# A change to a kernel

A Trainium2 kernel in Tile. Each change is traced through the code before it is run; then its result is given, and at the end why.

## The inputs

From the reference program:

~~~python
D_MODEL = 1024
BATCH = 1
SEQ = 512
DEPTH = 2
SSM_GROUP = 16
N_GROUPS = D_MODEL // SSM_GROUP
SSM_STATE = 64
N_HEADS = 16
HEAD_DIM = D_MODEL // N_HEADS
ATTN_DIM = N_HEADS * HEAD_DIM
D_FF = 4 * D_MODEL
Q_BLOCK = 128
N_A_LAYERS = DEPTH // 2
N_B_LAYERS = DEPTH - N_A_LAYERS
RMS_EPS = 1e-6
DT_MIN = 1e-3
DT_MAX = 1e-1
DEPTH_2 = 1
MEM_LEN = 256
DIFF_HEADS = 8
DIFF_HEAD_DIM = 64
DIFF_V_DIM = 2 * DIFF_HEAD_DIM
DIFF_QK_WIDTH = DIFF_HEADS * 2 * DIFF_HEAD_DIM
DIFF_WIDTH = DIFF_HEADS * DIFF_V_DIM
CONV_WIDTH = D_MODEL
CONV_K = 3
MEM_HEADS = 4
MEM_HEAD_DIM = 256
MEM_WIDTH = MEM_HEADS * MEM_HEAD_DIM
N_BRANCH = 3
D_FF_2 = 4 * D_MODEL
NORM_EPS = 1e-6
MASK_VALUE = -1e30
SPLIT_SIZES = (DIFF_QK_WIDTH, DIFF_QK_WIDTH, DIFF_WIDTH, 3 * CONV_WIDTH, MEM_WIDTH, N_BRANCH * D_MODEL)
SPLIT_POINTS = tuple(int(v) for v in np.cumsum(SPLIT_SIZES)[:-1])
PROJ_WIDTH = int(sum(SPLIT_SIZES))
_drawn_inputs = setup_inputs
def setup_inputs(seed=0):
    out = dict(first_inputs(seed))
    for name, value in second_inputs(seed + 1).items():
        if name != "x":
            out[name + "_2"] = value
    return out
def setup_inputs(seed=0):
    import zlib
    import numpy as np
    out = dict(_drawn_inputs(seed))
    spreads = {}
    factors = {'ssm_a_re': 64.0,
     'norm_mem_g_2': 8.0,
     'q_norm_g_2': 6.577,
     'k_norm_g_2': 6.163,
     'lam_k1_2': 2.997,
     'lam_q2_2': 24.141,
     'lam_k2_2': 64.0,
     'subln_g_2': 11.855,
     'mq_norm_g_2': 8.0,
     'mk_norm_g_2': 8.0,
     'norm_mlp_g_2': 3.802}
    for name, (base, spread) in spreads.items():
        noise = np.random.default_rng([zlib.crc32(name.encode()), seed]).standard_normal(out[name].shape)
        drawn = base * np.exp(spread * noise) if base else spread * noise
        out[name] = __import__('jax').numpy.asarray(drawn.astype(out[name].dtype))
    for name, factor in factors.items():
        out[name] = (out[name] * factor).astype(out[name].dtype)
    return out
~~~

## The kernel

This version passes the check below. Parts that the changes do not touch are left out, as marked.

~~~python
import math
from contextlib import ExitStack
import numpy as np
import concourse.bass as bass
import concourse.tile as tile
from concourse import mybir
F32 = mybir.dt.float32
F32R = mybir.dt.float32r
I32 = mybir.dt.int32
AF = mybir.ActivationFunctionType
ALU = mybir.AluOpType
AX = mybir.AxisListType
P = 128
S = 512
D = 1024
M = 256
EPS = 1e-6
NEG = -1e30
MAGIC = 12582912.0
LAM_INIT = 0.8 - 0.6 * math.exp(-0.3 * 0)
AHEAD = 2
UBUFS = 10
SQ = (0, 1, 2, 3)
WH = (3, 5, 7)
WO = (4, 6, 8)
NT = (1, 2, 3, 5, 7)
NF = (1, 2, 5)
NM = (2, 3, 4)
PAIR = "pair"
FG = 2
EA = ("a11", "s1", "a12")
SW = ("woo",)
N0 = (-16, -11, -10, -9, -8, -7, -6, -6, -4, -4, -3, -1)
N1 = (-10, -7, -6, -5, -4, -4, -3, -3, -2, -2, -1, 0)
LEAD = (N0, N1)
WB = 16
ME = ("PE", "Activation")
TB = 75 - WB
WE = {"1": 1, "2": 0, "3": 1, "4": 1, "a11": 0, "s1": 0, "a12": 0, "s2": 0, "a22": 0, "s4": 0, "s3": 0}
PAIRED = (0, 4, 1, 5, 2, 6, 3, 7)
EM = 0
VX = (0, 0)
DF = (1,)
WL = (1, 1)
FILL = (9, 0, 2, 0, 1, 1, 0, 0, 2, 3, 0, 1, 1, 0, 1, 1, 0, 0, 0, 0, 2, 0, 1, 1, 0, 0, 0, 0, 0, 1, 0, 0, 2, 0, 1, 1, 0, 0, 1, 0, 0, 0, 0, 0, 6, 0, 2, 2, 0, 2, 6, 5, 1, 3)
MULT, ADD, SUB, MAX, MIN = ALU.mult, ALU.add, ALU.subtract, ALU.max, ALU.min
C_MSK, C_SH, C_SF, C_LT, C_HM, C_END = 0, 128, 176, 224, 230, 246
GAINS = ("mlp0", "mlp1", "kv", "mix1", "fin", "mix2", "mlp2", "mem")
G_OFF = {n: 8 * i for i, n in enumerate(GAINS)}
O_QN, O_KN, O_SUB, O_MQ, O_MK, O_BG, O_CW, O_BF, O_END = 64, 65, 66, 67, 69, 71, 95, 119, 120
def const_pack():
    c = np.zeros((P, C_END), np.float32)
    r = np.arange(P)
    c[:, C_MSK:C_MSK + 128] = np.where(r[None, :] > r[:, None], NEG, 0.0)
    for h in range(2):
        c[64 * h:64 * h + 64, C_SH + 16 + h] = 1.0
    c[:, C_SF + 16] = 1.0
    k = (r % 64) // 16
    c[:, C_LT + 0] = k == 2
    c[:, C_LT + 1] = k == 3
    c[:, C_LT + 2] = k < 2
    c[:, C_LT + 3] = -1.0 * (k == 0)
    c[:, C_LT + 4] = -1.0 * (k == 1)
    c[:, C_LT + 5] = k > 1
    for h in range(16):
        c[:, C_HM + h] = r % 16 == h
    return c
def bc_pack():
    b = np.zeros((64, 2, 8, 128), np.float32)
    for m in range(8):
        for o in (0, 32):
            b[o + 2 * m, 0, m, 0:64] = 1.0
            b[o + 2 * m + 1, 0, m, 64:128] = 1.0
            b[o + m, 1, m, :] = 1.0
    return b
def layout(**a):
    o = {}
    f = lambda k: np.asarray(a[k])
    c = np.ascontiguousarray
    o["cst"] = const_pack()
    o["idb"] = np.concatenate([np.eye(P), np.kron(np.eye(8), np.ones((16, 16)))], axis=1).astype(np.float32)
    o["bcs"] = bc_pack()
    x = f("x")[0]
    o["xT"] = c(x.T.reshape(8, P, S).transpose(1, 0, 2))
    o["xU"] = c(x.reshape(64, 8, 64, 16)[:, ::-1].transpose(1, 3, 2, 0).reshape(P, 64, 64))
    o["memT"] = c(f("mem_2")[0].T.reshape(8, P, M).transpose(1, 0, 2))
    def pair(v):
        return v.reshape((32, 2, 64) + v.shape[2:]).transpose(
            (1, 2, 0) + tuple(range(3, 1 + v.ndim))).reshape((P, 32) + v.shape[2:])
    pa = np.empty((P, 3, 32), np.float32)
    pa[:, 0] = pair(np.broadcast_to(f("ssm_log_dt")[0][:, None], (64, 64)))
    pa[:, 1] = pair(f("ssm_a_re")[0])
    pa[:, 2] = pair(f("ssm_a_im")[0])
    o["spA"] = pa
    o["spB"] = np.stack([pair(f("ssm_b_re")[0]), pair(f("ssm_b_im")[0])], axis=1)
    o["spC"] = np.stack([pair(f("ssm_c_re")[0].transpose(0, 2, 1)),
                         pair(f("ssm_c_im")[0].transpose(0, 2, 1))], axis=1)
    gd = np.zeros((P, 2, 64), np.float32)
    gd[:16, 0] = f("mix_norm")[0].reshape(64, 16).T
    gd[:16, 1] = f("ssm_d")[0].reshape(64, 16).T
    o["gd"] = gd
    gb = f("mix_norm")[0].reshape(32, 2, 16).transpose(1, 0, 2)
    o["gB"] = c(np.repeat(gb, 64, axis=0))
    col = lambda v: v.reshape(-1, P).T
    pc = np.zeros((P, O_END), np.float32)
    for n, v in zip(GAINS, (f("mlp_norm")[0], f("mlp_norm")[1], f("kv_norm"), f("mix_norm")[1], f("final_norm"),
                            f("norm_mix_g_2")[0], f("norm_mlp_g_2")[0], f("norm_mem_g_2")[0])):
        pc[:, G_OFF[n]:G_OFF[n] + 8] = col(v)
    pc[:, O_QN] = np.tile(f("q_norm_g_2")[0], 2)
    pc[:, O_KN] = np.tile(f("k_norm_g_2")[0], 2)
    pc[:, O_SUB] = f("subln_g_2")[0]
    pc[:, O_MQ:O_MQ + 2] = col(f("mq_norm_g_2")[0])
    pc[:, O_MK:O_MK + 2] = col(f("mk_norm_g_2")[0])
    pc[:, O_BG:O_BG + 24] = col(f("b_gate_2")[0])
    for i in range(3):
        pc[:, O_CW + 8 * i:O_CW + 8 * i + 8] = col(f("conv_w_2")[0][i])
    pc[:, O_BF] = np.tile(f("b_f"), 8)
# ... lines 118 to 120 left out
    def stat(w):
        kk, n = w.shape
        return c(w.reshape(kk // D, 8, P, n // P, P).transpose(3, 0, 2, 1, 4))
    def mov(w):
        return c(w.reshape(4, 2, P, 2, S).transpose(3, 0, 2, 1, 4))
    wg = f("ssm_w_glu")[0].reshape(4, 8, 2, 16, 2 * D).transpose(0, 2, 1, 3, 4).reshape(D, 2 * D)
    o["glu"] = stat(wg)
    for l in range(2):
        o[f"w1_{l}"] = stat(f("mlp_w1")[l])
        o[f"w2_{l}"] = stat(f("mlp_w2")[l])
    o["w1_2"] = stat(f("w_mlp_in_2")[0])
    o["w2_2"] = stat(f("w_mlp_out_2")[0])
# ... lines 133 to 135 left out
    o["wf"] = stat(np.tile(kvf[:, 2 * D:], (1, 8)))
# ... lines 137 to 149 left out
class Ctx:
    def __init__(self, nc, tc, a):
        self.nc, self.tc, self.a = nc, tc, a
        self.es, self.pe_ = ExitStack(), ExitStack()
        self.cp = self.pool(self.es, "cp", 1)
        self.wp = self.pool(self.es, "wp", 2)
        self.sm = self.pool(self.es, "sm", 2)
        self.zp = self.pool(self.es, "zp", 16)
        self.pm = self.pool(self.es, "pm", 2, space=bass.MemoryType.PSUM)
        self.tp = self.pa = None
        self.due = []
        self.rest = nc.vector
        self.n = 0
    def pool(self, es, n, b, **k):
        return es.enter_context(self.tc.tile_pool(name=n, bufs=b, **k))
    def close(self):
        self.pe_.close()
        self.es.close()
    def nm(self, s):
        self.n += 1
        return f"{s}_{self.n}"
    def t(self, s="t", dt=F32):
        return self.tp.tile([P, S], dt, tag="t", name=self.nm(s), bufs=TB - UBUFS)
    def u(self, s="u", dt=F32):
        return self.tp.tile([P, S], dt, tag="u", name=self.nm(s), bufs=UBUFS)
    def x(self, s, dt=F32R):
        return self.zp.tile([P, S], dt, tag="z", name=self.nm(s))
    def ps(self, s="ps"):
        return self.pa.tile([P, S], F32, tag="at", name=self.nm(s))
    def psum(self, bufs, banks=0):
        self.pe_.close()
        self.pa = self.pool(self.pe_, "pa", bufs, space=bass.MemoryType.PSUM, reuse_waits="tile")
        if banks:
            t = [self.pa.tile([P, S], F32, tag=f"bank{i}", name=self.nm("bank"), bufs=1) for i in range(5)]
            self.bank = [(t[2 * i], t[2 * i + 1], t[4][:, 256 * i:256 * i + 256]) for i in range(2)]
    def acc(self, s="acc"):
        return self.pm.tile([P, S], F32, tag="acc", name=self.nm(s))
    def macc(self, s="macc"):
        return self.pq.tile([P, S], F32, tag="mem", name=self.nm(s))
    def load_consts(self):
        nc = self.nc
        self.cst = self.cp.tile([P, C_END], F32, name="cst")
        d = self.cp.tile([P, 256], F32, name="idb")
        nc.sync.dma_start(d, self.a["idb"])
        self.ident, self.blk = d[:, 0:128], d[:, 128:256]
        self.ones = self.cp.tile([P, 128], F32, name="ones")
        nc.vector.memset(self.ones, 1.0)
        self.pc = self.cp.tile([P, O_END], F32, name="pcol")
        self.cr = self.cp.tile([P, 256 + C_LT - C_SH], F32R, name="cstr")
        self.ident_r, self.mask_r, self.sel = self.cr[:, 0:128], self.cr[:, 128:256], self.cr[:, 256:]
    def load_more(self):
        nc = self.nc
        nc.sync.dma_start(self.cst, self.a["cst"])
        nc.scalar.copy(self.ident_r, self.ident)
        nc.scalar.copy(self.mask_r, self.cst[:, C_MSK:C_MSK + 128])
        nc.scalar.copy(self.sel, self.cst[:, C_SH:C_LT])
    def gain(self, n):
        return self.pc[:, G_OFF[n]:G_OFF[n] + 8]
# ... lines 208 to 220 left out
    def rsqrt(self, out, ms, pool, shape):
        y = pool.tile(shape, F32, name=self.nm("rq_y"), tag=f"rq_y{shape[1]}")
        p = pool.tile(shape, F32, name=self.nm("rq_p"), tag=f"rq_p{shape[1]}")
        self.newton(out, ms, y, p)
    def exp(self, out, x, pool, shape):
        v = self.nc.vector
        w = shape[1]
        mk = lambda n, dt=F32: pool.tile(shape, dt, name=self.nm(n), tag=f"{n}{w}")
        k, r, acc, xc, sc = mk("ek"), mk("er"), mk("ea"), mk("ex"), mk("es", I32)
# ... lines 230 to 239 left out
    def hilo(self, src, hi, lo):
        self.nc.scalar.copy(hi, src)
        self.nc.vector.tensor_tensor(lo, src, hi.bitcast(F32), SUB)
    def raw(self, ap):
        w = self.wp.tile([P, 8, 128], F32, tag="wraw", name=self.nm("wraw"), bufs=4)
        self.nc.sync.dma_start(w.rearrange("p a b -> p (a b)"), ap.rearrange("p a b -> p (a b)"))
        return w
    def plan(self):
        o = [("glu", (m + d, 0), None) for m in range(8) for d in (8, 0)]
        two = lambda n, m0, c=0: o.extend((n, ((m, c), (m + 1, c)), PAIR) for m in range(m0, m0 + 8, 2))
        def mlp(n):
            for c in range(4):
                o.extend((f"w1_{n}", (8 * c + m, 0), None) for m in PAIRED)
                two(f"w2_{n}", 0, c)
        mlp(0)
        v = lambda n, half, g: o.extend((n, (half, kp), g) for kp in range(4))
# ... lines 256 to 283 left out
        self.order, self.used, self.now, self.ready, self.steps, self.at = o, 0, 0, {}, [], []
        t = 0
        for i, (name, idx, x) in enumerate(o):
            self.at.append(t)
            if x == PAIR:
                self.steps.extend((t + d, i, f) for d, f in zip(LEAD[o[i - 1][2] == PAIR], self.combine(i, name, idx)))
                t += 7
            else:
                d = 4 * AHEAD
                for b, y in ((1, 4), (2, 5)):
                    if i >= b and o[i - b][2] == PAIR and (b == 1 or o[i - 1][2] != PAIR):
                        d = y
                self.steps.append((t - d, i, lambda i=i, name=name, idx=idx, x=x: self.parts(i, name, idx, x)))
# ... lines 297 to 299 left out
    def parts(self, i, name, idx, gain):
        ap = self.a[name][idx]
        w = self.raw(ap)
        if gain is not None:
            sh = list(ap.shape)
            o = sh[1] * idx[1]
            f = w.rearrange("p a b -> p (a b)").rearrange("p (a b) -> p a b", a=sh[1])
            g = self.gain(gain)[:, o:o + sh[1]] if sh[1] < 8 else self.gain(gain)
            self.nc.gpsimd.tensor_tensor(f, f, g.unsqueeze(2).to_broadcast(sh), MULT)
        hl = [self.narrow(w[:, 4 * j:4 * j + 4], self.rest) for j in range(2)]
        self.ready[i] = tuple([x[j] for x in hl] for j in range(2))
    def narrow(self, w, e):
        hi, lo = (self.hp.tile([P, S], F32R, tag="w", name=self.nm(n), bufs=WB) for n in ("whi", "wlo"))
        x, y = (t.rearrange("p (a b) -> p a b", b=128) for t in (hi, lo))
        self.nc.scalar.copy(x, w)
        e.tensor_tensor(y, w, x.bitcast(F32), SUB)
        return hi, lo
    def combine(self, i, name, idx):
# ... lines 318 to 320 left out
        def load():
            for o in range(2):
                ap = self.a[name][idx[o]]
                if name[:2] == "w2":
                    for k in range(2):
                        q[o + 1, k + 1] = self.t("pw")
                        self.nc.sync.dma_start(q[o + 1, k + 1], ap[:, 4 * k:4 * k + 4].rearrange("p a b -> p (a b)"))
                else:
                    w = self.raw(ap).rearrange("p a b -> p (a b)")
                    q[o + 1, 1], q[o + 1, 2] = w[:, 0:S], w[:, S:2 * S]
        def parts(n, key):
            def do():
                hi, lo = r[n] = [self.hp.tile([P, S], F32R, tag="w", name=self.nm(n), bufs=WB) for n in ("whi", "wlo")]
                self.nc.scalar.copy(hi, q[key])
                W[n].tensor_tensor(lo, q[key], hi.bitcast(F32), SUB)
            return do
        def sub(n, out, x, y, op=SUB):
            def do():
                if out not in q:
                    q[out] = self.u("ws")
                W[n].tensor_tensor(q[out], q[x], q[y], op)
            return do
        W = {n: (v, g_)[x] for n, x in WE.items()}
# ... lines 344 to 346 left out
    def supply(self, t):
        self.now = max(self.now, t)
        while self.steps and self.steps[-1][0] <= self.now:
            self.steps.pop()[2]()
    def weights(self, key):
        assert self.order[self.used] == key, (self.order[self.used], key)
        self.supply(self.at[self.used])
        self.used += 1
        return self.ready.pop(self.used - 1) if key[2] != PAIR else self.ready[self.used - 1]
    def later(self, n, fn):
        self.due.append([n, fn])
    def tick(self):
        now = []
        for d in self.due:
            d[0] -= 1
            if d[0] <= 0:
                now.append(d)
        self.due = [d for d in self.due if d[0] > 0]
        for d in now:
            d[1]()
    def flush(self):
        while self.due:
            self.tick()
    def group(self, name, idx, xs, fold=None, p=None):
        p, run = self.begin(name, idx, xs, fold, p)
        run(0, 8 * len(idx))
        return p
    def begin(self, name, idx, xs, fold=None, p=None):
        pe = self.nc.tensor
        self.tick()
        p = self.acc() if p is None else p
        last = 8 * len(idx) - 1
        w = {}
        def run(k0, k1):
            for i in range(k0, k1):
                if i // 8 not in w:
                    w[i // 8] = self.weights((name, idx[i // 8], fold))
                hi, lo = w[i // 8]
                k = i % 8
                if k and k % 2 == 0:
                    self.supply(self.now + 1)
                xh, xl = xs[0][i], xs[1][i]
                c = slice(128 * (k % 4), 128 * (k % 4) + 128)
                wh, wl = hi[k // 4][:, c], lo[k // 4][:, c]
                pe.matmul(p, wh, xh, start=i == 0, stop=False)
                pe.matmul(p, wh, xl, start=False, stop=False)
                pe.matmul(p, wl, xh, start=False, stop=i == last)
        return p, run
    def tokens(self, name, xs, half, fold=None, each=None):
        pe = self.nc.tensor
        acc = [self.ps("acv") for _ in range(4)]
# ... lines 398 to 412 left out
    def pair(self, name, idx, B, h1, h2, add, early=False):
        self.tick()
        w = self.weights((name, idx, PAIR))
        L, H = slice(0, 256), slice(256, 512)
        X, Y, Z, V = self.ps("sx")[:, L], self.ps("sy")[:, L], self.ps("sz")[:, L], self.acc("sv")[:, L]
        o = {11: h1[:, L], 12: h1[:, H], 21: h2[:, L], 22: h2[:, H]}
        seen = set()
        prods = {"a11": (X, 11, True, (11,)), "s1": (Y, "t1", True, (22,)), "a12": (Z, 21, True, (11,)),
                 "s2": (X, "t2", False, (12,)), "a22": (V, "t4", True, (21,)), "s4": (Y, 22, False, (12,)),
                 "s3": (X, "t3", False, (21, 22))}
        seq = [(a, range(4)) for a in prods]
        if early:
            seq = [(a, range(3)) for a in EA] + [(a, (3,)) for a in EA] + [x for x in seq if x[0] not in EA]
        for a, ks in seq:
            p, b, start, into = prods[a]
            hi, lo = w[a]
            for k in ks:
                xh, xl = B[b, k]
                c = slice(128 * k, 128 * k + 128)
                for i, (l, r) in enumerate(((hi, xh), (hi, xl), (lo, xh))):
                    self.nc.tensor.matmul(p, l[:, c], r, start=start and k == i == 0, stop=k == 3 and i == 2,
                                          skip_group_check=True)
            if k < 3:
                continue
            for q in into:
                add(o[q], p, q not in seen)
                seen.add(q)
            if a != "s3":
                self.supply(self.now + 1)
    def fresh(self, o, p, first):
        if first:
            self.nc.scalar.copy(o, p)
        else:
            self.nc.vector.tensor_tensor(o, p, o, ADD)
    def pair_new(self, name, idx, B, n="pn", early=False):
        o = self.t(n), self.t(n)
        self.pair(name, idx, B, *o, self.fresh, early)
        return o
    def quarters(self, B, k, e1, e2, make, e=None):
        v = e or self.nc.vector
        L, H = slice(0, 256), slice(256, 512)
# ... lines 454 to 466 left out
        B[11, k] = x, y
# ... lines 468 to 470 left out
        acc = [self.u("ssum") for _ in sums]
# ... lines 472 to 475 left out
                self.hilo(h[m], a, b)
            else:
                s_.activation(a, h[m], AF.Copy, scale=g[:, m:m + 1])
                v.scalar_tensor_tensor(b, h[m], g[:, m:m + 1], a.bitcast(F32), MULT, SUB)
            hi.append(a)
            lo.append(b)
            for i, (f, e) in enumerate(sums):
                q = sq[(len(sums) * m + i) % 4] if m else acc[i]
                s_.activation(q, h[m], AF.Square, scale=1.0 if f is None else f[:, m:m + 1])
                if m:
                    e.tensor_tensor(acc[i], acc[i], q, ADD)
        return (hi, lo), acc
    def halves(self, x, e):
        hi, lo = self.t("sh", F32R), self.t("sl", F32R)
        self.nc.scalar.copy(hi, x)
        e.tensor_tensor(lo, x, hi.bitcast(F32), SUB)
        return hi, lo
    def colsum(self, acc):
        p = self.ps("csum")
        for t in range(4):
            for i, x in enumerate(acc):
                self.nc.tensor.matmul(p[:, 2 * t:2 * t + 2], x[:, 128 * t:128 * t + 128], self.ones_r[:, 0:2],
                                      start=i == 0, stop=i == 1)
        return p[:, 0:8].rearrange("p (t x) -> p t x", x=2)[:, :, 0]
    def allsum(self, acc):
        p = self.ps("rbp")
        for i, x in enumerate(acc):
            self.nc.tensor.matmul(p, self.ones_r, x, start=i == 0, stop=i == 1)
        return p
    def small(self, n, w=4):
        return self.sm.tile([P, w], F32, tag=f"{n}{w}", name=self.nm(n))
    def diag(self, col):
        v = self.nc.vector
        dg, r = [], self.sm.tile([P, 2, 4], F32R, name=self.nm("dgc"), tag="dgc")
        v.tensor_copy(r[:, 0], col)
        v.tensor_tensor(r[:, 1], col, r[:, 0].bitcast(F32), SUB)
        for i in range(2):
            dg.append(self.t("dg", F32R))
            v.tensor_tensor(dg[i].rearrange("p (t q) -> p t q", q=P), self.ident.unsqueeze(1).to_broadcast([P, 4, P]),
                            r[:, i].bitcast(F32).unsqueeze(2).to_broadcast([P, 4, P]), MULT)
        return dg
    def bcast(self, dg, name="rb"):
        p = self.allsum(dg)
        rb = self.t(name)
        self.nc.scalar.copy(rb, p)
        return rb
    def rcol(self, p):
        ms, rc = self.small("ms"), self.small("rc")
        self.nc.vector.tensor_scalar(ms, p, 1.0 / D, EPS, MULT, ADD)
        self.rsqrt(rc, ms, self.sm, [P, 4])
        return rc
    def glu(self, x, zs):
        v, s_ = self.nc.vector, self.nc.scalar
        for m in range(8):
            early = self.ps if m < 2 else self.acc
            pg = self.group("glu", [(8 + m, 0)], zs, p=early())
            th = self.t("th")
            s_.activation(th, pg, AF.Tanh, scale=0.5)
            pv = self.group("glu", [(m, 0)], zs, p=early())
            v.scalar_tensor_tensor(th, th, 1.0, pv, ADD, MULT)
            v.scalar_tensor_tensor(x[m], th, 0.5, x[m], MULT, ADD)
        return x
    def mlp(self, h, n, out=None):
        v, s_, g_, pe = self.nc.vector, self.nc.scalar, self.nc.gpsimd, self.nc.tensor
        xs, (sq,) = self.split(h, self.gain(f"mlp{n}"), ((None, EM and g_ or v),))
        R, F, B, wait = {}, {}, {}, []
        L, H = slice(0, 256), slice(256, 512)
        def n0():
            R["q"] = self.halves(sq, g_)
        def n1():
            R["d"] = self.diag(self.rcol(self.colsum(R["q"])))
        def n2():
            R["b"] = self.bcast(R["d"])
            while wait:
                hidden(*wait.pop(0))
        for i, f in zip(NM, (n0, n1, n2)):
            self.later(i, f)
        def cut(src, n, k, o):
            if (n, k) not in B:
                B[n, k] = self.t(n, F32R), self.t(n, F32R)
            a, b = (x[:, 256 * o:256 * o + 256] for x in B[n, k])
            s_.copy(a, src)
            v.tensor_tensor(b, src, a.bitcast(F32), SUB)
            return a, b
        def hidden(src, k, half):
            e = self.t("e")
            v.scalar_tensor_tensor(e, src, 0.0, R["b"], MAX, MULT)
            s_.activation(e, e, AF.Square)
            if not half:
                t = self.u("t1")
                F[k] = e, t
                B[11, k] = cut(e[:, L], "b1t", k, 0)
                v.tensor_tensor(t[:, L], e[:, H], e[:, L], SUB)
                B["t1", k] = cut(t[:, L], "b1t", k, 1)
                return
            e1, t = F.pop(k)
            x, y = self.t("b2", F32R), self.t("b2", F32R)
            self.hilo(e, x, y)
            B[21, k], B[22, k] = (x[:, L], y[:, L]), (x[:, H], y[:, H])
            z = self.u("t2")
            v.tensor_tensor(z[:, L], e[:, H], t[:, L], SUB)
            v.tensor_tensor(z[:, H], e[:, L], z[:, L], SUB)
            x, y = self.t("t24", F32R), self.t("t24", F32R)
            self.hilo(z, x, y)
            B["t2", k], B["t4", k] = (x[:, L], y[:, L]), (x[:, H], y[:, H])
            v.tensor_tensor(t[:, H], e1[:, H], e[:, H], SUB)
            B["t3", k] = cut(t[:, H], "t3t", k // 2, k % 2)
        add = lambda o, p, first: v.tensor_tensor(o, p, o, ADD)
        with self.tc.manual_schedule(engines={getattr(mybir.EngineType, e) for e in ME}):
            for c in range(4):
                B.clear()
                first = []
                if c == 0 and FG:
                    first = [self.begin(f"w1_{n}", [(m, 0)], xs) for m in PAIRED[:FG]]
                    for r in ((0, 6), (6, 8)):
                        for x in first:
                            x[1](*r)
                for m in PAIRED:
                    p = first.pop(0)[0] if first else self.group(f"w1_{n}", [(8 * c + m, 0)], xs)
                    if "b" in R:
                        hidden(p, m % 4, m // 4)
                    else:
                        u = self.t("u")
                        s_.copy(u, p)
                        wait.append((u, m % 4, m // 4))
                for m in range(0, 8, 2):
                    self.pair(f"w2_{n}", ((m, c), (m + 1, c)), B, h[m], h[m + 1], add)
                    if c == 3 and out is not None:
                        self.nc.sync.dma_start(out[:, m], h[m])
                        self.nc.sync.dma_start(out[:, m + 1], h[m + 1])
    def scores(self, pairs, s):
        pe = self.nc.tensor
        X, Y, Z = self.bank[s]
        out = [Y[:, 0:128], Z, Y[:, 128:512], X]
        for qb in (1, 3, 0, 2):
            L = 128 * (qb + 1)
            for i, (l, r) in enumerate(pairs):
                pe.matmul(out[qb], l[:, 128 * qb:128 * qb + 128], r[:, 0:L], start=i == 0, stop=False,
                          skip_group_check=True)
            pe.matmul(out[qb][:, L - 128:L], self.ident_r, self.mask_r, start=False, stop=True,
                      skip_group_check=True)
        return out
    def softmax(self, sc, scale=None):
        v, s_ = self.nc.vector, self.nc.scalar
        X, Y, Z = (self.t(n) for n in ("px", "py", "pz"))
        o = [Y[:, 0:128], Z[:, 0:256], Y[:, 128:512], X]
        nm, su, rs = self.small("nm"), self.small("su"), self.small("rs")
        nm2 = nm if scale is None else self.small("nm2")
        for qs in ((1,), (3, 0, 2)) if scale is not None else ((1,), (3,), (0,), (2,)):
            for qb in qs:
                v.tensor_reduce(nm[:, qb:qb + 1], sc[qb], AX.X, MAX, negate=True)
            if scale is not None:
                c = slice(1, 2) if len(qs) == 1 else slice(0, 4)
                v.tensor_tensor(nm2[:, c], nm[:, c], scale[:, c], MULT)
            for qb in qs:
                c = slice(qb, qb + 1)
                s_.activation(o[qb], sc[qb], AF.Exp, bias=nm2[:, c], scale=1.0 if scale is None else scale[:, c],
                              accum_out=su[:, c])
        v.reciprocal(rs, su)
        return o, rs
    def transposed(self, pr, s, z=None):
        pe = self.nc.tensor
        X, Y, Z = self.bank[s]
        Z = Z if z is None else z
        o = [X, Y[:, 0:384], Z, Y[:, 384:512]]
        for kb in (0, 1, 3, 2):
            for qb in range(kb, 4):
                pe.transpose(o[kb][:, 128 * (qb - kb):128 * (qb - kb) + 128],
                             pr[qb][:, 128 * kb:128 * kb + 128], self.ident)
        hl = []
        for p, w in ((X, 512), (Y, 512), (Z, 256)):
            a, b = (self.t(n, F32R)[:, :w] for n in ("ph", "pl"))
            self.hilo(p, a, b)
            hl.append((a, b))
        return [hl[0], tuple(x[:, 0:384] for x in hl[1]), hl[2], tuple(x[:, 384:512] for x in hl[1])]
    def pv(self, o, pt, vh, vl):
        pe = self.nc.tensor
        for kb in range(4):
            ah, al = pt[kb]
            d = o[:, 128 * kb:512]
            pe.matmul(d, vh[kb], ah, start=kb == 0, stop=False, skip_group_check=True)
            pe.matmul(d, vh[kb], al, start=False, stop=False, skip_group_check=True)
            pe.matmul(d, vl[kb], ah, start=False, stop=kb == 3, skip_group_check=True)
    def normed(self, h, rb, g=None):
        v, xs = self.nc.vector, ([], [])
        def each(kp):
            for m in (2 * kp, 2 * kp + 1):
                n = self.u("xn")
                if g is None:
                    v.tensor_tensor(n, h[m], rb(), MULT)
                else:
                    v.scalar_tensor_tensor(n, h[m], g[:, m:m + 1], rb(), MULT, MULT)
                make = self.x if kp < 3 else lambda s: self.t(s, F32R)
                x, y = make("nh"), make("nl")
                self.hilo(n, x, y)
                xs[0].append(x)
                xs[1].append(y)
        return xs, each
    def token_parts(self, acc, rc):
        v, s_ = self.nc.vector, self.nc.scalar
        vh, vl = [], []
        for t in range(4):
            a, b = self.t("vh", F32R), self.t("vl", F32R)
            s_.activation(a, acc[t], AF.Copy, scale=rc[:, t:t + 1])
            v.scalar_tensor_tensor(b, acc[t], rc[:, t:t + 1], a.bitcast(F32), MULT, SUB)
            vh.append(a)
            vl.append(b)
        return vh, vl
# ... lines 684 to 696 left out
    def pv2(self, o, pt, vs):
        pe = self.nc.tensor
        for kb in range(4):
            ah, al = pt[kb]
            c = slice(128 * kb, 512)
            pe.matmul(o[:, c], vs[kb], ah, start=kb == 0, stop=False, skip_group_check=True)
            pe.matmul(o[0:64, c], vs[kb][:, 0:64], al, start=False, stop=kb == 3, skip_group_check=True)
    def fox(self, h):
# ... lines 705 to 709 left out
        N = {}
        hd = self.dp.tile([8, P, S], F32, name="hd")
        def n0():
            N["q"] = self.halves(sq, v)
            for m in range(8):
                nc.sync.dma_start(hd[m], h[m])
        def n1():
            N["c"] = self.rcol(self.colsum(N["q"]))
            N["d"] = self.diag(N["c"])
        def n2():
            N["b"] = self.bcast(N["d"])
        for i, f in zip(NF, (n0, n1, n2)):
            self.later(i, f)
        acc = self.tokens("wv", xs, 0, "kv")
# ... lines 724 to 739 left out
        L, R = self.t("L"), self.t("R")
# ... lines 741 to 784 left out
        def outputs():
            for i in range(2):
                part.append(self.begin("wo", [(i, 0)], (oh, ol)))
            for i in range(2):
                for k in range(0, 6, 2):
                    part[i][1](k, k + 2)
                    yield
            for i in range(2):
                part[i][1](6, 7)
                yield
        def fillers():
            for m in range(2, 8):
                yield from keys(m)
                yield from queries(m)
            yield from outputs()
# ... lines 800 to 802 left out
        def head(n):
            m, i = n // 2, n % 2
            k, q = kq[m][i], kq[m][2 + i]
            return self.softmax(self.scores([(q, k), (qb_[m % 2][i], kb_[m % 2][i])], i))
# ... lines 807 to 809 left out
        self.psum(1, 5)
        self.rest = WL[0]and g_ or v
        with self.tc.manual_schedule(engines={mybir.EngineType.PE}):
            sf = head(0)
# ... lines 814 to 850 left out
    def square_parts(self, z, fast=False):
        g_ = self.nc.gpsimd
        q, hi, lo = self.t("sq"), self.t("qh", F32R), self.t("ql", F32R)
        self.nc.scalar.activation(hi, z, AF.Square)
        if fast:
            self.nc.scalar.activation(q, z, AF.Square)
        else:
            g_.tensor_tensor(q, z, z, MULT)
        g_.tensor_tensor(lo, q, hi.bitcast(F32), SUB)
        return hi, lo
    def rms(self, qs, half, width, put, back=True, when=WH):
# ... lines 862 to 864 left out
        R = {}
        def sums():
            p = self.ps("rsum")
            n = 2 * len(qs)
            for k in range(n):
                o = c + 16 - w * (k // 2)
                pe.matmul(p[0:32, :], self.sel[:, o:o + 32], qs[k // 2][k % 2], start=k == 0, stop=k == n - 1)
            R["s"] = self.t("rsum")
            nc.scalar.copy(R["s"][0:32], p[0:32, :])
        def columns():
            p = self.ps("rcol")
            for t in range(4):
                pe.transpose(p[:, 32 * t:32 * t + 32], R["s"][0:32, 128 * t:128 * t + 128], self.ident[0:32, 0:32])
            r = R["c"] = self.sm.tile([P, 4, 32], F32, tag="rsqr", name=self.nm("rsqr"))
            nc.gpsimd.memset(r, 0.0)
            ms, y, z = (self.sm.tile([P, 4, 8], F32, tag=n, name=self.nm(n))[:, :, 0:nr] for n in ("rsqm", "rsqy", "rsqz"))
            v.tensor_scalar(ms, p[:, 0:128].rearrange("p (t r) -> p t r", r=32)[:, :, 0:nr], 1.0 / width, EPS, MULT, ADD)
            self.newton(r[:, :, 0:nr], ms, y, z)
            if not back:
                put(r, None)
        def rows():
            put(R["c"], self.rows_back(R["c"], 4))
        for i, f in zip(when, (sums, columns, rows) if back else (sums, columns)):
            self.later(i, f)
    def rows_back(self, r, n):
        p = self.ps("rback")
        for t in range(n):
            self.nc.tensor.transpose(p[0:32, 128 * t:128 * t + 128], r[:, t], self.ident)
        rh = self.t("rh", F32R)
        w = 128 * n
        self.nc.scalar.copy(rh[0:32, :w], p[0:32, :w])
        self.nc.vector.tensor_tensor(rh[32:64, :w], p[0:32, :w], rh[0:32, :w].bitcast(F32), SUB)
        return rh
    def rbc(self, rh, i, full, n=S):
        p = self.ps("rbc")
        b = self.bcs[(1 if full else 0) + i // 4][0:64, 128 * (i % 4):128 * (i % 4) + 128]
        self.nc.tensor.matmul(p[:, :n], b, rh[0:64, :n], start=True, stop=True)
        return p[:, :n]
    def ssm(self, es):
# ... lines 904 to 912 left out
        BUFS = {"zr": 2, "zi": 2, "vr": 2, "vi": 2, "wt": 2}
        def qt(n, tag=None, dt=F32):
            tag = tag or n
            return (vq if tag in ("vr", "vi", "vx", "y") else zq).tile([P, 8, 128], dt, name=self.nm(n), tag=tag, bufs=BUFS.get(tag, 1))
        self.scratch, self.past = lambda n, tag: qt(n, tag, F32R), 0
        pa = sp.tile([P, 3, 32], F32, name="spA")
        nc.sync.dma_start(pa, a["spA"])
        gd = sp.tile([P, 2, 64], F32, name="gd")
# ... lines 921 to 924 left out
        def fill():
            for _ in range(next(fills)):
                next(mem, None)
# ... lines 928 to 937 left out
        self.room = lambda n, q: sp.tile([P, 16, 64], F32R, name=n, tag=f"xu{q}", bufs=1)
        for q in range(4):
            t = sp.tile([P, 16, 64], F32, name=f"xu{q}", tag=f"xu{q}", bufs=1)
# ... lines 941 to 947 left out
        ldt, are, aim = pa[:, 0], pa[:, 1], pa[:, 2]
        T = sp.tile([P, 8, 256], F32, name="tt")
        hr, hi = (sp.tile([P, 8, 128], F32, name=f"hb{j}") for j in range(2))
        cb = sp.tile([P, 2, 8, 32], F32, name="cb")
        r8s = [sp.tile([P, 8, 64], F32, name=f"r8{i}") for i in range(2)]
# ... lines 953 to 961 left out
        def small(n, w):
            return sp.tile([P, w], F32, name=n)
        pr_ = self.ps("ssps")
        for q in range(4):
            sq = qt("sq", ("zr", "zi")[q % 2]).rearrange("p a b -> p (a b)").rearrange("p (g c) -> p g c", c=64)
            s_.activation(sq, xu[q], AF.Square)
            for i in range(2):
                pe.matmul(pr_, self.blk, sq[:, 8 * i:8 * i + 8].rearrange("p g c -> p (g c)"),
                          start=q == i == 0, stop=q == 3 and i == 1)
            if q % 2:
                fill()
# ... lines 973 to 986 left out
        W = 3 * 32
# ... lines 988 to 1016 left out
        lr, li, ls = (sp.tile([P, 9, 32], F32, name=n) for n in ("lr", "li", "ls"))
        m1, m2 = s2.tile([P, 4, 32], F32, name="m1", tag="kt"), s2.tile([P, 4, 32], F32, name="m2", tag="dg", bufs=1)
# ... lines 1019 to 1023 left out
        be = sp.tile([P, 2, 32], F32, name="be")
# ... lines 1025 to 1046 left out
        lb = [sp.tile([P, 8, 32], F32, name=f"lb{i}") for i in range(3)]
# ... lines 1048 to 1058 left out
        tab = [sp.tile([P, 2, 32, 8], F32, name=f"tab{i}") for i in range(3)]
        tlm = sp.tile([P, 32, 8], F32, name="tlm")
# ... lines 1061 to 1066 left out
        def tw(n, b=1):
            return s2.tile([P, 8, 64], F32, name=self.nm(n), tag=n, bufs=b)
        def cmul(e, re, im, tmp, tmp2, view, f, g):
            e.tensor_tensor(view(re), f[2], g[0], MULT)
            e.tensor_tensor(view(tmp), f[0], g[1], MULT)
            if tmp2 is not tmp:
                e.tensor_tensor(view(tmp2), f[1], g[2], MULT)
            e.tensor_tensor(im, re, tmp, ADD)
            if tmp2 is tmp:
                e.tensor_tensor(view(tmp2), f[1], g[2], MULT)
            e.tensor_tensor(re, re, tmp2, SUB)
# ... lines 1078 to 1081 left out
        def inputs(Q):
            zr, zi, x = qt("zr"), qt("zi"), qt("zx")
            cmul(v, zr, zi, x, qt("zy"), f4, [lv(t, 0, Q) for t in lb], [bv(t[:, gs(Q)]) for t in (bre, bd, bs)])
            st[Q]["z"] = (zr, zi)
        def scale(Q):
            (v if Q < 2 else g_).tensor_tensor(xu[Q], xu[Q], rU.unsqueeze(1).to_broadcast([P, 16, 64]), MULT)
        def tables(Q):
            ec, es_, x, r8 = tw("ec", 2), tw("es", 2), tw("tx"), r8s[Q % 2]
            vw = lambda t: t.rearrange("p g (a b) -> p g a b", b=8)
            hb_ = lambda t: t[:, gs(Q)].unsqueeze(3).to_broadcast([P, 8, 8, 8])
            lb_ = lambda t: t[:, gs(Q)].unsqueeze(2).to_broadcast([P, 8, 8, 8])
            cmul(g_, ec, es_, x, x, vw, [hb_(t) for t in th], [lb_(t) for t in tl])
            s_.copy(r8[:, :, 1:], rho8[:, 8 * Q:8 * Q + 8].unsqueeze(2).to_broadcast([P, 8, 63]))
            st[Q]["e"] = (ec, es_, r8)
        def outputs(Q):
            vr, vi, x = qt("vr"), qt("vi"), qt("vx")
            cmul(g_, vr, vi, x, x, f4, [lv(t, 1, Q) for t in (lr, li, ls)],
                 [bv(t[:, gs(Q)]) for t in (cre, cd, cs_)])
            st[Q]["v"] = (vr, vi)
        def ztaps(Q):
# ... lines 1102 to 1116 left out
            kk = s2.tile([P, 16, 16], F32, name=self.nm("kk"), tag="kk")
            kts = []
            for hf in range(2):
# ... lines 1120 to 1124 left out
                kt = s2.tile([P, 128], F32, name=self.nm("kt"), tag="kt")
# ... lines 1126 to 1146 left out
        def taps(Q):
            kk = st[Q]["k"]
            dg = s2.tile([16, 16, 16], F32, name=self.nm("dg"), tag="dg", bufs=1)
            v.tensor_tensor(dg, self.ident[0:16, 0:16].unsqueeze(1).to_broadcast([16, 16, 16]),
                            dU[0:16, 16 * Q:16 * Q + 16].unsqueeze(2).to_broadcast([16, 16, 16]), MULT)
            v.tensor_tensor(kk[0:16], kk[0:16], dg, ADD)
            for j in range(8):
                nc.sync.dma_start(T[16 * (7 - j):128, j, :], kk[0:16 * (j + 1)].rearrange("p g c -> p (g c)"))
# ... lines 1155 to 1197 left out
        def gelu(Q):
            y = st[Q]["y"]
            zt = [s2.tile([P, S], F32, name=self.nm("zt"), tag="zt") for _ in range(2)]
            for hf in range(2):
                p = self.acc("zp")
                for i in range(4):
                    pe.transpose(p[:, 128 * i:128 * i + 128], y[:, 4 * hf + i], self.ident)
                for g2 in range(2):
                    src = p.rearrange("p (j g c) -> p j g c", g=2, c=64)[:, :, g2]
                    dst = zt[g2].rearrange("p (c j) -> p j c", j=8)[:, 4 * hf:4 * hf + 4]
                    s_.activation(dst, src, AF.Gelu_apprx_tanh)
            st[Q]["t"] = zt
        def parts(Q):
            for zt in st[Q]["t"]:
                x, y = self.x("zh"), self.x("zl")
                self.hilo(zt, x, y)
                zh.append(x)
                zl.append(y)
# ... lines 1216 to 1270 left out
    def mem_kv(self):
        nc, v, s_, g_, pe, a = self.nc, self.nc.vector, self.nc.scalar, self.nc.gpsimd, self.nc.tensor, self.a
        self.mkd = self.dp.tile([4, P, S], F32, name="mkd")
        self.mvd = self.dp.tile([4, P, S], F32, name="mvd")
        mt, first = [], None
        for i in range(4):
            t = self.mp.tile([P, 2, M], F32, tag="mt", name=self.nm("mt"), bufs=4)
# ... lines 1278 to 1281 left out
        tmp = lambda n: self.mp.tile([P, S], F32, tag="mtmp", name=self.nm(n), bufs=3)
        def colsums(p, q, o, first, last):
            for t in range(2):
                for j in range(2):
                    pe.matmul(p[:, o + t:o + t + 1], q[:, M * j + 128 * t:M * j + 128 * t + 128], self.ones[:, 0:1],
                              start=first and j == t == 0, stop=last and j == 1, skip_group_check=True)
        qa = None
        for i in range(4):
# ... lines 1290 to 1297 left out
        ms, rc, mks = (self.cp.tile(sh, F32, name=n) for n, sh in (("mms", [P, 2]), ("mrc", [P, 2]), ("mks", [P, 2, 4])))
        def norm():
            p = self.macc("mcs")
            colsums(p, qa, 0, True, True)
            v.tensor_scalar(ms, p[:, 0:2], 1.0 / D, EPS, MULT, ADD)
            self.rsqrt(rc, ms, self.sm, [P, 2])
        yield
        late = None
        for h in range(4):
            z = tmp("mz")
            for j in range(2):
# ... lines 1309 to 1311 left out
                for k in range(8):
                    pe.matmul(p[:, :M], w[:, k], x[k], start=k == 0, stop=k == 7)
                    if k % 2 and k < 7:
                        yield
                s_.copy(z[:, M * j:M * j + M], p[:, :M])
                if j and late is not None:
                    late()
                    late = None
# ... lines 1320 to 1325 left out
            def late(q=q, h=h):
                p = self.macc("msum")
                colsums(p, q, 0, True, True)
                s_.copy(mks[:, :, h], p[:, 0:2])
# ... lines 1330 to 1332 left out
        VE = [(v, g_)[i] for i in VX]
        hi, lo = [], []
        for i in range(4):
# ... lines 1336 to 1339 left out
            l = self.mp.tile([P, S], F32R, tag="mt" if i else "mtmp", name=self.nm("vxl"), bufs=4 if i else 3)
# ... lines 1341 to 1345 left out
        for half in range(2):
            acc = [self.macc("mv") for _ in range(2)]
            for kp in range(4):
                w = self.raw(a["wmv"][half, kp]).rearrange("p a b -> p (a b)")
                wl = self.wp.tile([P, 8, 128], F32R, tag="wraw", name=self.nm("wmvl"), bufs=4).rearrange("p a b -> p (a b)")
# ... lines 1351 to 1353 left out
                for kk in range(2):
                    k, c = 2 * kp + kk, slice(S * kk, S * kk + S)
                    for t in range(2):
                        r = slice(128 * t, 128 * t + 128)
                        for i, (x_, w_) in enumerate(((hi, wh), (hi, wl), (lo, wh))):
                            pe.matmul(acc[t], x_[k][:, r], w_[:, c], start=k == i == 0, stop=k == 7 and i == 2)
                    if k < 7:
                        yield
# ... lines 1362 to 1366 left out
    def second(self, h):
# ... lines 1368 to 1371 left out
        gg = self.cp.tile([P, 8], F32, name="gg")
# ... lines 1373 to 1383 left out
        sc_ = self.cp.tile([P, 4 + 24], F32, name="scaled")
# ... lines 1385 to 1394 left out
        N = {}
        ms = self.small("ms2", 8)
        r1, r2, rc = self.small("r1"), self.small("r2"), self.small("r12")
        def n0():
            N["q1"] = self.halves(sq1, v)
            N["q2"] = self.halves(sq2, v)
        def n1():
            v.tensor_scalar(ms[:, 0:4], self.colsum(N["q1"]), 1.0 / D, EPS, MULT, ADD)
            self.rsqrt(r1, ms[:, 0:4], self.sm, [P, 4])
        def n2():
            v.tensor_tensor(ms[:, 4:8], r1, r1, MULT)
            v.tensor_tensor(ms[:, 4:8], ms[:, 4:8], self.colsum(N["q2"]), MULT)
            v.tensor_scalar(ms[:, 4:8], ms[:, 4:8], 1.0 / D, EPS, MULT, ADD)
            self.rsqrt(r2, ms[:, 4:8], self.sm, [P, 4])
            v.tensor_tensor(rc, r1, r2, MULT)
            N["d"] = self.diag(rc)
        def n3():
            N["b"] = self.bcast(N["d"], "rb12")
            N["d1"] = self.diag(r1)
        def n4():
            rb1 = self.bcast(N["d1"], "rb1")
            for m in range(8):
                x2 = self.t("x2")
                v.scalar_tensor_tensor(x2, h[m], gf[:, m:m + 1], rb1, MULT, MULT)
                nc.sync.dma_start(self.x2d[m], x2)
        for i, f in zip(NT, (n0, n1, n2, n3, n4)):
            self.later(i, f)
        acc = self.tokens("wvd", xs, 0)
        vh, vl = self.token_parts(acc, rc)
        xn, each = self.normed(h, lambda: N["b"], gg)
        acc = self.tokens("wvd", xs, 1, None, each)
        vd = self.dp.tile([8, P, S], F32, name="vd")
# ... lines 1427 to 1434 left out
        def steps(run):
            for k in range(0, 8, 2):
                if k == 4:
                    self.tick()
                run(k, k + 2)
                if k < 6:
                    yield
# ... lines 1442 to 1474 left out
        def gate(br, m):
            p, run = self.begin("win", [(56 + 8 * br + m, 0)], xs)
            yield from steps(run)
            th = self.t("th")
            s_.activation(th, p, AF.Tanh, scale=0.5, bias=sc_[:, 4 + 8 * br + m:5 + 8 * br + m])
            ths[br, m] = th
            yield
# ... lines 1482 to 1497 left out
        def fillers():
            for n in range(9, 16):
                yield from project(n)
            for m in range(8):
                yield from gate(0, m)
            for m in range(8):
                yield from mqueries(m)
        more = fillers()
        def fill(n):
            for _ in range(n):
                next(more, None)
        def scored(hd, s):
            q, k, l = qk[hd][s]
            return self.scores([(q, k), (q, l)], s)
        def softmaxed(hd, s, sc):
            return self.softmax(sc, cols[hd // 2][:, :, 2 * (hd % 2) + s])
        oraw, osq, oh, ol = [], [], [], []
        self.rest = WL[1] and g_ or v
        with self.tc.manual_schedule(engines={mybir.EngineType.PE}):
            for n in range(9):
# ... lines 1518 to 1563 left out
        mkr = self.cp.tile([P, 2, 32], F32, name="mksr")
        g_.memset(mkr, 0.0)
        y, q = (self.sm.tile([P, 2, 4], F32, name=self.nm(n), tag=n) for n in ("mny", "mnq"))
        self.newton(mkr[:, :, 0:4], mks, y, q)
        while len(zm) < 8:
            fill(1)
            if len(zm) in (3, 6) and len(oh) < 4 * (len(zm) // 3):
                for hd in range(len(oh), len(oh) + 4):
                    p = self.rbc(N["o", hd // 4], hd % 4, True)
# ... lines 1573 to 1580 left out
        X = {}
        L, H = slice(0, 256), slice(256, 512)
# ... lines 1583 to 1604 left out
        mrd = self.dp.tile([8, P, S], F32, name="mrd")
# ... lines 1606 to 1657 left out
        def fill(n):
            for _ in range(n):
                jobs.pop(0)()
# ... lines 1661 to 1725 left out
        def merges(w, src, make, br, after=lambda k: None):
            if w in SW:
                B = {}
# ... lines 1729 to 1746 left out
        def merged(m, br, p):
            th = ths.pop((br, m))
            v.scalar_tensor_tensor(th, th, 1.0, p, ADD, MULT)
            if br == 2:
                x = self.t("mrg")
                nc.sync.dma_start(x, mrd[m])
                mrg.append(x)
            v.tensor_tensor(mrg[m], mrg[m], th, ADD)
# ... lines 1755 to 1757 left out
        BO = {}
        merges("wco", ys, self.x if "wco" in SW else tr, 1, lambda k: "woo" in SW and self.quarters(BO, k, mrg[2 * k], mrg[2 * k + 1], tr))
        out = []
        for m in range(8):
# ... lines 1762 to 1764 left out
        if "woo" in SW:
            add = lambda o, p, first: v.scalar_tensor_tensor(o, p, 0.5, o, MULT, ADD)
            for m in range(0, 8, 2):
                self.pair("woo", ((m, 0), (m + 1, 0)), BO, out[m], out[m + 1], add, m == 0)
        else:
            ms_, _ = self.split(mrg)
# ... lines 1771 to 1774 left out
INS = ("cst", "idb", "bcs", "xT", "xU", "memT", "spA", "spB", "spC", "gd", "gB", "pcol", "lamv", "glu", "w1_0", "w2_0", "w1_1",
       "w2_1", "w1_2", "w2_2", "wk", "wv", "wf", "wq", "wo", "win", "wvd", "wmk", "wmv", "wao", "wco", "wmo", "woo")
def program(nc, tc, a):
    K = Ctx(nc, tc, a)
    K.load_consts()
    K.plan()
    K.dp = K.es.enter_context(tc.tile_pool(name="dp", bufs=1, space=bass.MemoryType.DRAM))
    with ExitStack() as es:
        K.x2d = K.dp.tile([8, P, S], F32, name="x2d")
        with tc.manual_schedule(engines={mybir.EngineType.PE}):
            zs = K.ssm(es)
    with ExitStack() as es:
        K.hp = K.pool(es, "hp", WB, reuse_waits="tile")
        K.ones_r = K.pool(es, "op", 1, reuse_waits="tile").tile([P, 128], F32R, name="ones_r")
# ... lines 1789 to 1803 left out
def kernel(**inputs):
# ... lines 1805 to 1809 left out
    for n in INS:
        a[n] = nc.dram_tensor(n, arrays[n].shape, mybir.dt.from_np(arrays[n].dtype), kind="ExternalInput").ap()
    a["y"] = nc.dram_tensor("y", (P, 8, S), F32, kind="ExternalOutput").ap()
# ... lines 1813 to 1818 left out
~~~

## The check

Each version is built for the chip and then run in the instruction-level simulator with its race detector on. The run must end, and the outputs must be finite and agree with the reference within bounds. A version can fail by a data race, a semaphore race, a deadlock, NaN or inf, wrong values, a read of memory that it has not written, or a refusal by the build. The simulator fills memory that was never written with NaN and refuses most reads of bytes that still belong to an earlier tile. Tile gives a tile its slot at its first write; tiles of one tag take their slots in the order in which the code first writes them, while other ready work may be reordered; a deadlock over slots is found when the kernel is built. The race detector takes semaphore waits and drains, with what follows from them, as order. Queue order serves between TensorE's matmuls and transposes, except in the row-tile case below; on another engine it does not order a compute instruction's write after an earlier compute instruction's read, whatever the distance. It also counts as data races, when nothing orders them, two engines on one PSUM bank and 32-partition quadrant, reads included; two matmuls from different row tiles of one tiling mode into one bank and quadrant; and two Pool instructions in which different Q7 cores both read or both write the same 16 partitions, the cores being counted from each operand's start partition. A wait on an engine's compute instruction covers its earlier compute instructions. Most reads of SBUF or PSUM bytes last written under another tensor's name are refused, padding included.

## Change 1, to the kernel above

~~~diff
--- before.py
+++ after.py
@@ -25,9 +25,9 @@
 WO = (4, 6, 8)
 NT = (1, 2, 3, 5, 7)
 NF = (1, 2, 5)
-NM = (2, 3, 4)
+NM = (1, 4, 5)
 PAIR = "pair"
-FG = 2
+FG = 3
 EA = ("a11", "s1", "a12")
 SW = ("woo",)
 N0 = (-16, -11, -10, -9, -8, -7, -6, -6, -4, -4, -3, -1)
~~~

### Trace

1. Hunk, first line: `NM = (2, 3, 4)` becomes `NM = (1, 4, 5)`. It moves the tick counts at which `mlp` calls n0 (halves of the square sum), n1 (colsum, rcol, diag) and n2 (bcast, which sets `R["b"]`). It touches tags "t" and "at" and the small tags. Hunk, second line: `FG = 2` becomes `FG = 3`. It touches tag "acc" of pool `pm`, tag "w" of `hp`, and the order of the first w1 matmuls at c == 0.

2. Ticks for `NM`. `begin` calls `self.tick()` once per group. `for i, f in zip(NM, (n0, n1, n2)): self.later(i, f)` runs before any begin in `mlp`. With FG = 3 the list comprehension calls begin for PAIRED[:3] = 0, 4, 1, giving ticks 1, 2, 3. Tick 1 runs n0, so `R["q"]` exists. The fourth group (m = 5) gives tick 4, so n1 reads `R["q"]` and sets `R["d"]`. The fifth (m = 2) gives tick 5, so n2 reads `R["d"]` and sets `R["b"]`.

3. Question: does any `hidden` run before `R["b"]`, or out of order? The m loop pops the three opened groups first. "b" is not in R, so each takes `s_.copy(u, p)` and `wait.append`. The fourth does the same. The fifth group's begin runs n2, whose `while wait:` loop calls hidden for (k, half) = (0,0), (0,1), (1,0), (1,1). The fifth then calls `hidden(p, 2, 0)`. Every half 1 follows its half 0, so `F.pop(k)` finds its entry. The key order is consistent, and the `NM` line closes on its values.

4. Weight order at FG = 3. The (0, 6) pass calls `weights` for m = 0, 4, 1 in turn, at i = 0 of each. In `plan`, `for m in PAIRED` gives the same order, so `assert self.order[self.used] == key` holds. The (6, 8) pass finds `i // 8 = 0` already in `w` and takes no new weights.

5. PSUM slots. `p = self.acc() if p is None else p` takes a tile of tag "acc" from `self.pool(self.es, "pm", 2, space=bass.MemoryType.PSUM)`. The tile call names no bufs of its own, so the tag has two slots. Three tiles A, B, C are now made before any is finished. The tile call itself gives no slot, so the first writes decide.

6. The PE stream by hand, first pass r = (0, 6). A: `pe.matmul(p, wh, xh, start=i == 0, ...)` at i = 0 takes slot 0, and 18 matmuls follow. B: slot 1, 18 matmuls. C: its i = 0 matmul needs a third slot of a two-slot tag, so it must wait until A or B is released. Second pass r = (6, 8): A gets its i = 6 and 7, with stop at `i == last` where last = 7; then B; then C.

7. Question: can A be released before C's first matmul? Release depends on all accessors of A. Those include A's own matmuls for i = 6 and 7, issued in the second pass, and the later `s_.copy(u, p)` in the m loop. Both come after C's first matmul in code order. The copy also needs A's last matmul to have written. B has the same accessors one place later.

8. Question: may the scheduler move A's i = 6, 7 matmuls ahead of C's first write? The block is under `with self.tc.manual_schedule(engines={getattr(mybir.EngineType, e) for e in ME})` with `ME = ("PE", "Activation")`, so TensorE keeps code order. The Trainium skill's TensorE page also states that matmuls run in program order, only LDWEIGHTS being pulled ahead. So C's first matmul waits for A's release, and A's release waits for matmuls behind C's first on the same queue. The cycle closes on itself.

9. Does the passing constant agree? FG = 2 opens exactly two tiles, A and B, with nothing between their two passes that takes "acc". The third group's first write comes after A's second pass and its copy or hidden. That fits two slots.

10. Remaining place: tag "w". `narrow` takes two tiles per call and `parts` calls it twice, so a group holds four of WB = 16. Three open groups hold 12, and supply with AHEAD = 2 prepares up to two more groups, 8 tiles, making 20 against 16. The ScalarE copies that write `whi` are in code order too, so they would stall for slots as well. The left-out part of `plan` orders the steps, so this stays a secondary pressure; it does not relieve step 8.

11. Could the acc tiles come from elsewhere? `self.begin(f"w1_{n}", [(m, 0)], xs)` passes no p, so all three are "acc". The body of `program` is partly left out, but no printed line enlarges `pm`, and `c == 0 and FG` is true on any call of `mlp`.

12. Forecast: the certain fault is the third accumulator's first matmul waiting for a slot whose release lies behind it in the fixed TensorE order. It does not depend on timing, and it should surface while the kernel is built, as a deadlock over slots. The `NM` change is consistent by itself, and the "w" pressure points the same way.

Verdict before the run: it deadlocks (chance of passing: 3 in 100).

### Result

The version deadlocked.

~~~text
DeadlockException: Deadlock detected!
Tile rsqr_2932_14362 (needed by I-14363, InstMemset from kernel.py::879) is waiting for a slot of tag 'rsqr' of pool 'sm' (bufs=2); all of that tag's slots are held by rsqr_2743_13573, rsqr_2821_13889.
Tile acc_416_2305 (needed by I-2372, InstMatmult from kernel.py::391) is waiting for a slot of tag 'acc' of pool 'pm' (bufs=2); all of that tag's slots are held by acc_414_2303, acc_415_2304.
Tile whi_433_2398 (needed by I-2400, InstTensorCopy from kernel.py::314) is waiting for a slot of tag 'w' of pool 'hp' (bufs=16); all of that tag's slots are held by whi_382_2178, whi_389_2215, whi_418_2308, whi_420_2312, whi_423_2336, whi_425_2340, whi_428_2364, whi_430_2368, wlo_383_2179, wlo_390_2216, wlo_419_2309, wlo_421_2313, wlo_424_2337, wlo_426_2341, wlo_429_2365, wlo_431_2369.
Tile wraw_607_3268 (needed by I-3269, InstDMACopy from kernel.py::245) is waiting for a slot of tag 'wraw' of pool 'wp' (bufs=4); all of that tag's slots are held by wraw_432_2396, wraw_449_2475, wraw_489_2601, wraw_602_3219.
If the tiles on a line above must be live at the same time, raise bufs= for their tag or give some of them another tag.
  line 1813, in kernel: with tile.TileContext(nc, schedule_with_timeline_sim=True) as tc:
~~~

## Trying a fix

Steps 6 to 8 found this: `acc_416`, third of the opened groups, waits at I-2372 for tag "acc" (bufs=2), held by `acc_414` and `acc_415`. FG = 3 needs a third accumulator; pool `pa` supplies one through `self.ps`, as `glu` already does, while enlarging `pm` would likely exceed eight banks.

~~~diff
--- before.py
+++ after.py
@@ -587,5 +587,6 @@
                 first = []
                 if c == 0 and FG:
-                    first = [self.begin(f"w1_{n}", [(m, 0)], xs) for m in PAIRED[:FG]]
+                    first = [self.begin(f"w1_{n}", [(m, 0)], xs, p=self.ps() if i > 1 else None)
+                             for i, m in enumerate(PAIRED[:FG])]
                     for r in ((0, 6), (6, 8)):
                         for x in first:
~~~

The third group no longer needs an "acc" slot, and its copy precedes the `colsum` that next takes "at". Tag "w" remains tight: at `whi_433` its sixteen slots are full, but the third group's first four steps and the first group's second pass release two each, exactly the four needed. The left-out `psum` calls and a fourth waiting `u` tile in tag "t" remain risks, both small, so a pass is likely. Chance of passing: 88 in 100.

The patched version passed the check.

The run confirms that the third accumulator was the fault: the patch cures it, adds no order beyond what the change asked for, and keeps `FG = 3` and the new `NM`. It gives up one "at" slot until the `s_.copy(u, p)` has read it. The count of `pa` rests on left-out `psum` calls. The two hunk lines were not tested apart, and the patched version was not run on a chip.

## Why change 1 failed

Deciding rule: a slot is taken at the first write and freed after the last use, so under a fixed TensorE order no more groups of one tag may be open than it has slots. The slot rule is the check's, and the fixed order comes from `manual_schedule` with `ME`. Before the change `FG = 2` protected these lines, since two open groups matched the two of `pm`.

On a chip. The build stops while the instructions are being ordered, so no program exists and nothing reaches a chip.

The trace in hindsight. The forecast was right, and steps 5 to 8 decided it. In step 6 the 18 matmuls of a group's first pass include the one that takes the slot, so 17 follow it; nothing turns on this.

Step 10 goes too far. It counts four "w" tiles for every open group, but the first `narrow` pair of a group serves k-steps 0 to 3 only, so those of the first and second groups are free after the first pass. The message's 16 holders fit that: two tiles each of the first two groups and four each of the next three, with a sixth group waiting. The sixth also shows the preparation reaching a third group beyond the open three, where step 10 allows two. The patched version keeps `WB = 16` and three open groups and built, so this was a stall behind the accumulator and not a second fault, and step 12 should not have counted it as pointing the same way. The `rsqr` and `wraw` lines of the message are stalls too: the patched version leaves the bufs of those tags unchanged and built.

Steps 2 and 3, on `NM`, are borne out by the patched version, which ran with (1, 4, 5) and three open groups.

To carry over. When a change raises how many accumulation groups are opened before any is finished, compare that count with the bufs of the PSUM tag they share, and check whether the finishing matmuls sit behind the new group's first matmul in a fixed engine order.
